# A change to a kernel

A Trainium2 kernel in raw Bass. Each change is traced through the code before it is run; then its result is given, and at the end why.

## The inputs

From the reference program:

~~~python
D_MODEL = 2048
BATCH = 1
SEQ = 256
DEPTH = 1
PLE_DIM = 256
ATTN_HEADS = 16
ATTN_KV_HEADS = 4
ATTN_HEAD_DIM = 64
ATTN_GROUP = ATTN_HEADS // ATTN_KV_HEADS
ATTN_Q_WIDTH = ATTN_HEADS * ATTN_HEAD_DIM
ATTN_KV_WIDTH = ATTN_KV_HEADS * ATTN_HEAD_DIM
WINDOW = 128
ATTN_BLOCK = 128
ROPE_THETA = 10000.0
HGRN_WIDTH = D_MODEL // 2
HGRN_EXPAND = 128
HGRN_HEADS = HGRN_WIDTH // HGRN_EXPAND
HGRN_DK = HGRN_EXPAND
HGRN_DV = HGRN_WIDTH // HGRN_HEADS
HGRN_CHUNK = 64
D_FF = ((8 * D_MODEL + 3 * 256 - 1) // (3 * 256)) * 256
RMS_EPS = 1e-6
IN_SIZES = (ATTN_Q_WIDTH, ATTN_KV_WIDTH, ATTN_KV_WIDTH,
            HGRN_HEADS * HGRN_DK, HGRN_HEADS * HGRN_DK, HGRN_HEADS * HGRN_DV, HGRN_HEADS * HGRN_DV,
            D_MODEL, D_MODEL)
IN_WIDTH = sum(IN_SIZES)
DEPTH_2 = 2
D_FOURIER = D_MODEL // 2
FOURIER_GROUPS = 8
FOURIER_GROUP_DIM = D_FOURIER // FOURIER_GROUPS
V_HEAD_DIM = 128
D_ATTN = D_MODEL // 2
N_HEADS = D_ATTN // V_HEAD_DIM
QK_NOPE_DIM = 128
def setup_inputs(seed=0):
    out = dict(first_inputs(seed))
    for name, value in second_inputs(seed + 1).items():
        if name != "x":
            out[name + "_2"] = value
    return out
def setup_inputs(seed=0):
    import zlib
    import numpy as np
    out = dict(_drawn_inputs(seed))
    spreads = {}
    factors = {'attn_sinks': 3.077,
     'hgrn_gnorm': 3.795,
     'g_mix_post': 3.887,
     'g_ffn_pre': 3.934,
     'g_ffn_post': 5.387,
     'g_ple_pre': 8.0,
     'g_ple_post': 5.672,
     'b_ada_2': 8.0,
     'q_norm_2': 8.0,
     'w_q_b_2': 4.884,
     'kv_norm_2': 8.0}
    for name, (base, spread) in spreads.items():
        noise = np.random.default_rng([zlib.crc32(name.encode()), seed]).standard_normal(out[name].shape)
        drawn = base * np.exp(spread * noise) if base else spread * noise
        out[name] = __import__('jax').numpy.asarray(drawn.astype(out[name].dtype))
    for name, factor in factors.items():
        out[name] = (out[name] * factor).astype(out[name].dtype)
    return out
~~~

## The kernel

This version passes the check below. Parts that the changes do not touch are left out, as marked.

~~~python
from collections import deque
from contextlib import ExitStack
from dataclasses import dataclass
import numpy as np
import concourse.bass as bass
from concourse import mybir
# ... lines 7 to 12 stand in the diff
P = 128
D = 2048
DFF = 5632
EPS = 1e-6
MAGIC = 12582912.0
ALPHA = 4.0 ** 0.25
TWO_PI = 2.0 * np.pi
C1 = 6.28125
# ... lines 21 to 24 left out
FPARTS = ((0, 4), (4, 8), (8, 11))
# ... lines 26 to 33 left out
def constants():
# ... lines 35 to 42 left out
    for n, L in enumerate(LEVELS):
# ... lines 44 to 47 left out
    half = 32
# ... lines 49 to 64 left out
class Block:
# ... lines 66 to 74 left out
    split: int = 0
# ... lines 76 to 82 left out
def plan():
    b = []
    def add(name, n, w, row0, nk, n0, nw, ph, pair0=0, **k):
# ... lines 86 to 96 left out
    for n in range(4):
        add("wo", n, "w_out", 0, 16, 512 * n, 512, "H2", evict="dve", split=4 if n == 3 else 0)
    for z, (p0, p1) in enumerate(FPARTS):
# ... lines 100 to 107 left out
    for n in range(4):
        add("pgate", n, "w_ple_gate", 0, 16, 512 * n, 512, "Y3", whole="hwx" if n == 0 else "",
            split=8 if n == 3 else 0)
    for l in range(2):
# ... lines 112 to 126 left out
        for n in range(4):
            add(f"wo{l}", n, f"w_out_2@{l}", 0, 16, 512 * n, 512, z5, evict="dve", split=8 if n == 3 else 0)
    return b
BLK = plan()
INDEX = {(b.name, b.n): i for i, b in enumerate(BLK)}
SLOTS = []
UNITS = []
for _i, _b in enumerate(BLK):
# ... lines 135 to 137 left out
    _c = _nu - _b.split
    SLOTS += [(_i, u, (0, 1)) for u in range(_c)]
    if _b.split:
        SLOTS += [(_i, u, (0,)) for u in range(_c, _nu)]
        _b.half = len(SLOTS) - 1
# ... lines 143 to 145 left out
def blk(name, n=0):
    return BLK[INDEX[name, n]]
def slot(name, n=0, u=0):
    return blk(name, n).first + u
# ... lines 150 to 155 left out
LENT = [("Y", -1, None, last_unit("qkv", 2), "Y1"),
        ("H", slot("pgate", 1), last_unit("pproj", 3), last_unit("pgate", 3), "H50"),
        ("H", slot("wo0", 1), last_unit("za0", 1), last_unit("wo0", 3), "H51"),
        ("H", slot("wo1", 1), last_unit("za1", 1), last_unit("wo1", 3), "")]
def most(t):
    if t < 8:
        return t + 2 + max(0, t - 4) // 2
    for b in BLK:
        if b.name == "wo0" and b.split and b.half < t <= b.last:
            return b.g0 + b.nk // 2 + 1 + (t == b.last)
        if b.split and not b.turned and b.half < t <= b.last:
# ... lines 167 to 170 left out
    place, at = [], {}
# ... lines 172 to 183 left out
        at[t] = []
# ... lines 185 to 200 left out
def modulation_after():
    mixing = [i for i, b in enumerate(BLK) if (b.name == "gates" and b.n >= 6) or b.name in ("wa", "wh", "gate", "up", "down")
              or b.name == "wo"]
    order = [BLK[i].g0 + u for i in mixing for u in range(BLK[i].nk // 2)]
    edge = order.index(last_unit("wo", 3))
    ok = [g for j, g in enumerate(order) if j >= 4 and not edge - 4 < j <= edge + 14 and j < len(order) - 4]
    out, n = {}, 0
    for j, g in enumerate(ok):
        m = -(-256 * (j + 1) // len(ok))
        out[g] = list(range(n, m))
        n = m
    assert n == 256
    return out
MOD_AFTER = modulation_after()
# ... lines 215 to 221 stand in the diff
    mod: int
    place: object
    prev: object
    why: str
ITEMS, ITEM_OF, MOD_ITEM, ITEMS_AT, WINDOW_LAST = [], {}, {}, {}, {}
def items():
    old = {}
    ring, now = deque(), None
    for t in range(-1, NS):
        ITEMS_AT[t] = []
        for g in SPLIT_AT[t]:
            for m in [-1] + MOD_AFTER.get(g, []):
# ... lines 234 to 245 left out
                ITEMS.append(Item(g if m < 0 else -1, m, key, old.get((key, p[2])), p[2]))
                old[key, p[2]] = i
# ... lines 248 to 255 left out
class Sig:
    def __init__(self, sem):
        self.sem, self.n, self.count, self.sure = sem, 0, {}, False
    def up(self, *key, by=1):
        self.n += by
        if self.sure:
            assert self.count[key] == self.n, key
        else:
            assert key not in self.count, key
        self.count[key] = self.n
        return self.sem, by
    def dma(self, *key):
        return self.up(*key, by=16)
    def at(self, *key):
        return self.sem, self.count[key] if self.sure else 0
    def name(self, *key):
        self.count[key] = self.n
# ... lines 273 to 290 left out
    def wait_ge(self, sem, v):
        if self.seen.get(id(sem), 0) < v:
            self.i.wait_ge(sem, v)
            self.seen[id(sem)] = v
# ... lines 295 to 433 left out
def program(nc, A, out):
    es = ExitStack()
    with es:
# ... lines 437 to 448 left out
        HH = sb("hh", [P, 16, 256], F32R)
        HL = sb("hl", [P, 16, 256], F32R)
        AH = sb("ah", [P, 16, 256], F32R)
        AL = sb("al", [P, 16, 256], F32R)
        AR = sb("arena", [P, 88 * 256])
        BANK = [es.enter_context(nc.psum_tensor(f"bank{i}", [P, 512], F32)) for i in range(8)]
        S = Sigs(lambda name: es.enter_context(nc.semaphore(name)))
        OPND = {"H": (HH, HL), "Y": (AH, AL)}
        bank_of = {}
        def kb(off, size):
            return AR[:, off * 256:(off + size) * 256]
        def two(off, size):
            return kb(off, size).rearrange("p (m n) -> p m n", m=2)
        def raw_at(place):
            kind, i = place
            return RAW[:, i, :] if kind == "raw" else kb(i, 4)
        def landed(place):
            return S.get(f"d_{place[0]}{place[1]}")
        def split_at(g):
# ... lines 468 to 470 left out
            hi, lo = OPND[op]
            ks = slice(4 * i, 4 * i + 4)
            return hi[:, ks, :].rearrange("p k t -> p (k t)"), lo[:, ks, :].rearrange("p k t -> p (k t)")
# ... lines 474 to 494 left out
        WP, WT, GB2 = ST[:, 144:146], kb(8, 1)[0:2, 128:256], kb(10, 6)[0:2, :]
# ... lines 496 to 498 left out
        ZERO = kb(58, 1)
# ... lines 500 to 502 left out
        LB8, LB1 = kb(13, 1)[:, 0:16].rearrange("p (a c) -> p a c", a=2), kb(13, 1)[:, 16:24]
        RW = kb(14, 2)
        LBR = kb(32, 8).rearrange("p (a n) -> p a n", a=2)
        JUNK = kb(58, 2)
        AQT = kb(56, 8).rearrange("p (b s t) -> p b s t", b=2, s=4)
        AKT = kb(64, 2).rearrange("p (b t) -> p b t", b=2)
        AV, TA, TB, TC = two(66, 2), two(40, 4), two(44, 4), two(68, 4)
        TQ_ = [TA, two(48, 4)]
        TKV, ON = two(52, 4), two(48, 8)
        QT, KT, BT = (kb(o, 8).rearrange("p (b m h t) -> p b m h t", b=2, m=2, h=4) for o in (0, 8, 16))
        V, HG = two(24, 8), two(32, 8)
        GA = two(40, 16)
        GB = [two(o, 4) for o in (56, 60, 0, 4)]
# ... lines 516 to 521 stand in the diff
        WF_ = [kb(o, 4).rearrange("p (g n) -> p g n", g=8) for o in (56, 53)]
        AB = kb(80, 8).rearrange("p (m g n) -> p m g n", m=2, g=8)
        TX, TT2 = [two(0, 4), two(4, 4)], [kb(8, 2), kb(10, 2)]
        FY, FZ, CU = two(12, 8), two(29, 8), kb(37, 5)[:, 0:8 * 129].rearrange("p (g n) -> p g n", g=8)
        NB = kb(45, 1)[0:8, 0:129]
        QN = kb(29, 8).rearrange("p (h t) -> p h t", h=8)
        QR = kb(20, 4).rearrange("p (h t) -> p h t", h=4)
        KR = kb(24, 1)
        VN, ZT = two(54, 8), two(80, 4)
        TQ, TRK, TS = two(0, 4), two(4, 4), two(8, 4)
        KN = kb(45, 8).rearrange("p (h t) -> p h t", h=8)
        QV, QA, QB = two(0, 4), two(4, 4), two(8, 4)
        YA = two(37, 8)
        ONE, GBC, PART = kb(9, 1)[:, 0:128], kb(9, 1)[:, 128:160].rearrange("p (k c) -> p k c", k=2), kb(9, 1)[:, 160:166]
        JG, JZ, ZG3 = kb(9, 1)[:, 176:192], kb(60, 2), kb(62, 2)
        JA, JV, W3 = kb(8, 2), kb(10, 2), kb(12, 2)
        PB = [kb(o, 2).rearrange("p (h k) -> p h k", h=2) for o in (25, 27)]
        PT2 = [kb(84, 2), kb(62, 2)]
        GW, LG, LB = kb(0, 8), kb(32, 8), kb(40, 8)
        Z, DG = two(16, 16), kb(8, 1)[0:16, 0:128]
        xd = A["x"].rearrange("b (m p) d -> p (b m) d", p=P)
        od = out.rearrange("b (m p) d -> p (b m) d", p=P)
        def att_s(half):
            return kb(72 + 8 * half, 4).rearrange("p (h k) -> p h k", h=4)
        def att_p(half):
            return kb(76 + 8 * half, 4)
# ... lines 548 to 550 left out
        def hg_e(b):
            return kb(64 + 4 * b, 4)
        def hg_s(b):
            return kb(72 + 4 * b, 4).rearrange("p (m h t) -> p m h t", m=2, h=4)
        def hg_at(off, m_step, L, l_size):
            return bass.AP(tensor=AR[:, :].tensor, offset=off, ap=[[88 * 256, P], [m_step, 2], [2 * L, 256 // L], [1, l_size]])
        def hg_cut(k, L):
            o = 256 * k
            return hg_at(o, 512 + L, L, L), hg_at(o + L, 512 - L, L, L), hg_at(o + L - 1, 513, L, 1)
        def hg_x(b):
            return kb(80 + 2 * b, 2).rearrange("p (h t) -> p h t", h=4)
        def hg_stat(b, k):
            return ST[:, 56 + 16 * b + 8 * k:56 + 16 * b + 8 * k + 8]
# ... lines 564 to 569 stand in the diff
        BEFORE = {"H2": last_unit("gates", 7), "Y2": last_unit("wh", 3), "H30": last_unit("wo", 3),
                  "H31": last_unit("down", 3), "H32": last_unit("down", 7), "H4": last_unit("down", 7),
                  "Y3": last_unit("up", 10), "Y40": last_unit("pgate", 3), "Y41": last_unit("wo0", 3),
                  "Y50": last_unit("vb0", 1), "Y51": last_unit("vb1", 1)}
        def before(ph, p):
            if (ph, p // 2) in OP_LENT:
                return OP_LENT[ph, p // 2]
            return BEFORE[f"Y4{ph[2]}" if ph[:2] == "Y5" and p < 4 else ph] if ph != "H1" else None
        def drive(eng, main, stages):
            live = []
            for t in range(-1, NS + 40):
# ... lines 581 to 592 left out
                for g in list(live):
                    try:
                        next(g)
# ... lines 596 to 603 left out
        def sp(e):
            i = e.i
            def item(n):
# ... lines 607 to 610 left out
                elif it.why == "hgrn":
                    e.wait_ge(*S.p_op.at("Y1", 7))
                    e.wait_ge(*S.v_hgrn.at(1, "n", 1))
                elif it.why == "merged":
                    e.wait_ge(*S.p_op.at("H2", 7))
# ... lines 616 to 626 left out
                i.dma_start(dst, src).then_inc(*landed(it.place).dma(n))
            def x_t(p):
                a, b = 512 * p if p else -XC, 512 * p + 512
                i.dma_start(AR[:, 40 * 256 + a:40 * 256 + b], A["x_t"][:, XC + a:XC + b]).then_inc(*S.get(f"d_xt{p}").dma())
            def x_nat(c):
                cs = slice(512 * c, 512 * c + 512)
                i.dma_start(X0[:, :, cs], xd[:, :, cs]).then_inc(*S.get(f"d_x{c}").dma())
# ... lines 634 to 646 left out
            i.dma_start(CST[:, 0:K_IF], A["k_cst"]).then_inc(*S.d_cst.dma())
            i.dma_start(SINK, A["attn_sinks"].partition_broadcast(P).rearrange("p a n -> p (a n)")).then_inc(*S.d_sink.dma())
            i.dma_start(GN, A["hgrn_gnorm"].partition_broadcast(P).rearrange("p a n -> p (a n)")).then_inc(*S.d_gn.dma())
            for n in range(10, len(ITEMS)):
                item(n)
            for m in range(2):
                for n in (3, 0, 1, 2) if m else range(4):
                    e.wait_ge(*S.v_ln.at(1, m, n))
                    i.dma_start(od[:, m, n * 512:(n + 1) * 512], XR[:, m, n * 512:(n + 1) * 512]).then_inc(*S.d_out.dma(m, n))
            e.wait_ge(*S.d_out.at(1, 2))
        def pool(e):
            i = e.i
            e.wait_ge(*S.a_op.at("H1", 3))
            i.dma_start(CCOL[:, :], A["c_col"]).then_inc(*S.d_ccol.dma())
            i.dma_start(BCOL[:, :], A["b_col"]).then_inc(*S.d_bcol.dma())
            i.dma_start(LB8, A["hgrn_lb_logits"].rearrange("a (p c) -> p a c", c=8)).then_inc(*S.d_lb8.dma())
# ... lines 663 to 670 left out
            def lb():
# ... lines 672 to 674 left out
                i.dma_start(A["lb_row"].rearrange("a (p c) -> p a c", c=8), LB8).then_inc(*S.d_lbw.dma())
                e.wait_ge(*S.d_lbw.at())
                for a in range(2):
                    i.dma_start(LBR[:, a, :], A["lb_row"][a:a + 1, :].partition_broadcast(P)
                                .rearrange("p a n -> p (a n)")).then_inc(*S.d_lbr.dma(a))
# ... lines 680 to 687 left out
            def wa(n):
                yield
                cs = slice(n * 512, (n + 1) * 512)
                e.wait_ge(*S.p_op.at("Y1", 7))
                e.wait_ge(*S.p_hgrn.at(1, "o", 1))
                i.dma_start(XR[:, :, cs], xd[:, :, cs]).then_inc(*S.get(f"d_xr{n}").dma())
# ... lines 694 to 701 left out
            def wo_root(m):
                e.wait_ge(*S.v_rms.at("wo", m))
# ... lines 704 to 716 left out
            def pn():
                e.wait_ge(*S.p_unit.at(last_unit("wo", 3)))
                e.wait_ge(*S.v_res.at("Y2", 3))
                i.dma_start(PN, A["p_t"]).then_inc(*S.d_pn.dma())
                yield
            def prefetch(l):
                if l == 0:
                    e.wait_ge(*S.v_op.at("H4", 7))
                    e.wait_ge(*S.v_item.at(WINDOW_LAST["merged"]))
                    e.wait_ge(*S.a_sq.at("Y3", 3, 1))
                else:
                    e.wait_ge(*S.p_mla.at(0, 1, 3, "o"))
                    e.wait_ge(*S.p_mla.at(0, 0, 3, "o"))
                    e.wait_ge(*S.p_op.at("Y50", 7))
                i.dma_start(CS_[l], A["k_cs"].rearrange("(k p) n -> p k n", p=P)).then_inc(*S.d_mix.dma(l, 0))
                i.dma_start(CC_[l], A["k_cc"]).then_inc(*S.d_mix.dma(l, 1))
                i.dma_start(WF_[l], A["w_fmix_2"][l].rearrange("g c d -> c g d")).then_inc(*S.d_mix.dma(l, 2))
# ... lines 734 to 740 left out
            def fourier(l):
# ... lines 742 to 744 left out
                i.dma_start(CU[64:65, 0::2, :], NB[1::2, :]).then_inc(*S.d_ny.dma(l, 0))
                i.dma_start(CU[0:1, 1::2, :], NB[0::2, :]).then_inc(*S.d_ny.dma(l, 1))
# ... lines 747 to 757 left out
            def gate_row(l):
# ... lines 759 to 761 left out
                i.dma_start(A["g_row"][l].rearrange("(r c) -> r c", c=P), DG).then_inc(*S.d_grow.dma(l))
                e.wait_ge(*S.d_grow.at(l))
                i.dma_start(GW, A["g_row"][l:l + 1, :].partition_broadcast(P).rearrange("p a n -> p (a n)")).then_inc(*S.d_gw.dma(l))
            def ln_rows(l):
                e.wait_ge(*S.p_op.at(f"Y5{l}", 7))
                e.wait_ge(*S.p_mla.at(l, 1, 3, "o"))
                if l == 0:
                    for k, name in enumerate(("ln_g_2", "ln_b_2")):
                        i.dma_start(GBC[:, k, :], A[name][0:1, :].rearrange("a (p c) -> (a p) c", c=16)).then_inc(*S.d_gb.dma(k))
                for k, name in enumerate(("ln_g_2", "ln_b_2")):
                    i.dma_start(GB2[k:k + 1, :], A[name][l:l + 1, 0:1536]).then_inc(*S.d_gw2.dma(l, k))
# ... lines 773 to 786 left out
        def pe(e):
# ... lines 788 to 806 left out
            def t_pair(ph, p, nat):
                four(bank((ph, p), S.v_op, ph, p), nat).then_inc(*S.p_op.up(ph, p))
# ... lines 809 to 819 left out
            def unit(t):
# ... lines 821 to 824 left out
                if t == bl.first and b >= 2:
                    e.wait_ge(*(S.v_ev if BLK[b - 2].evict == "dve" else S.a_ev).at(b - 2))
                hi, lo = pair_of(bl.ph, bl.pair0 + u)
                wh, wl = split_at(g)
                op, first, last = (bl.ph, bl.pair0 + u), u == 0, u == bl.nk // 2 - 1
                if bl.whole and u == 0:
                    for z in bl.whole:
# ... lines 832 to 836 left out
                        else:
                            e.wait_ge(*S.v_op.at(*op))
                        for q in range(2):
                            if z == "h" and q:
                                e.wait_ge(*S.a_op.at(*op))
# ... lines 842 to 845 left out
                    x.then_inc(*S.p_unit.up(g))
                    return
                e.wait_ge(*S.v_item.at(ITEM_OF[g]))
                e.wait_ge(*S.v_op.at(*op))
                if bl.turned:
# ... lines 851 to 856 left out
                    if 1 in ms:
                        x.then_inc(*S.p_unit.up(g))
# ... lines 859 to 866 left out
                if 1 in ms:
                    x.then_inc(*S.p_unit.up(g))
# ... lines 869 to 881 left out
            def att(half):
                s, pt = att_s(half), att_p(half)
                for kvb in range(2):
                    e.wait_ge(*S.a_q.at(kvb, 1))
                    e.wait_ge(*S.a_k.at())
                    for n in range(2):
# ... lines 888 to 918 left out
                        for g in range(4):
                            for kt in range(nb):
                                for r in (0, 64):
                                    p0 = (g * nb + kt) * P + r
# ... lines 923 to 946 left out
            def hq(b):
                yield
                yield
                e.wait_ge(*S.a_ev.at(INDEX["hq", b]))
# ... lines 951 to 953 left out
            def hgrn(b):
                E, s, x = hg_e(b), hg_s(b), hg_x(b)
                for n, L in enumerate((128,) + LEVELS):
# ... lines 957 to 985 left out
                e.wait_ge(*S.a_ev.at(INDEX["hv", b]))
# ... lines 987 to 1014 left out
                        t = tr(bk[:, j * P:(j + 1) * P], ADA[l][:, (3 * h + j) * P:(3 * h + j + 1) * P])
                    t.then_inc(*S.p_mod.up(l, h))
                    yield
            def res_pair(ph, p):
                e.wait_ge(*S.v_res.at(ph, p // 2))
                t_pair(ph, p, XR[:, :, p * 256:(p + 1) * 256])
            def up(c):
# ... lines 1022 to 1027 stand in the diff
                    yield
            def mix(l):
                e.wait_ge(*S.d_mix.at(l, 2))
                for g in range(2):
                    bk = bank(("mix", l, g), S.a_mix, l, g)
                    mm(bk[:, :].rearrange("p (g n) -> p g n", g=4), CC_[l][:, g * P:(g + 1) * P], WF_[l][:, g::2, :],
                       True, True).then_inc(*S.p_mix.up(l, g))
            def h_pair(l, p):
                e.wait_ge(*S.a_norm.at(l, p // 2))
                e.wait_ge(*S.v_norm.at(l, p // 2))
                ph, nat = f"H5{l}", TX[p // 2 % 2][:, :, p % 2 * 256:(p % 2 + 1) * 256]
                t_pair(ph, p, nat)
            def h_turn(l, p):
                e.wait_ge(*S.a_norm.at(l, p // 2))
                e.wait_ge(*S.v_norm.at(l, p // 2))
                ph, nat = f"H5{l}", TX[p // 2 % 2][:, :, p % 2 * 256:(p % 2 + 1) * 256]
                for q, sig in enumerate((S.v_aff, S.a_aff)):
                    bk = bank((ph, p, q), sig, l, p)
                    for m in range(2):
                        t = tr(bk[:, m * P:(m + 1) * P], nat[:, m, q * P:(q + 1) * P])
                    t.then_inc(*(S.p_op.up(ph, p) if q else S.p_opa.up(ph, p)))
# ... lines 1049 to 1074 left out
            def cq(l):
                yield
                yield
                e.wait_ge(*S.a_ev.at(INDEX[f"cq{l}", 0]))
# ... lines 1079 to 1081 left out
            def ckv(l):
                yield from range(3)
                e.wait_ge(*S.a_ev.at(INDEX[f"ckv{l}", 0]))
# ... lines 1085 to 1113 left out
            def mla(l, z):
                pt = PT2[z]
                for j in range(4):
                    if z == 0:
                        e.wait_ge(*S.a_qr.at(l, j // 2))
                        e.wait_ge(*S.a_ev.at(INDEX[f"qn{l}", j // 2]))
                        e.wait_ge(*S.a_ev.at(INDEX[f"kn{l}", j // 2]))
# ... lines 1121 to 1148 left out
                    e.wait_ge(*S.a_ev.at(INDEX[f"vb{l}", j // 2]))
# ... lines 1150 to 1181 left out
        def act(e):
# ... lines 1183 to 1190 left out
            def copy(o, x, scale=1.0):
                return f(o, x, ACTF.Copy, scale=scale)
            def acc(b, m, n=512):
                return BANK[2 * (b % 2) + m][:, 0:n]
            def ended(name, n=0):
                e.wait_ge(*S.p_unit.at(last_unit(name, n)))
                return INDEX[name, n]
            def high(t):
                for n in ITEMS_AT[t]:
                    it = ITEMS[n]
                    if it.unit >= 0:
# ... lines 1202 to 1204 left out
                        if PLACE[g][1] is not None:
                            e.wait_ge(*S.p_unit.at(PLACE[g][1]))
                        copy(split_at(g)[0][:, 0:w], raw_at(it.place)[:, 0:w]).then_inc(*S.a_hi.up(g))
            def split(ph, p, scale=None):
                hi = pair_of(ph, p)[0]
                e.wait_ge(*S.p_op.at(ph, p))
                if before(ph, p) is not None:
                    e.wait_ge(*S.p_unit.at(before(ph, p)))
                ps = BANK[bank_of[ph, p]][:, :].rearrange("p (k t) -> p k t", k=2)
                if scale is None:
                    copy(hi, ps).then_inc(*S.a_op.up(ph, p))
                else:
                    x = copy(hi[:, 0, :], ps[:, 0, :], scale=scale[0])
                    if p == 0:
                        x.then_inc(*S.a_tile.up(ph))
                    copy(hi[:, 1, :], ps[:, 1, :], scale=scale[1]).then_inc(*S.a_op.up(ph, p))
            def begin():
                e.wait_ge(*S.v_zero.at())
                copy(ZERO[:, 129:130], ZERO[:, 128:129]).then_inc(*S.a_pre.up())
            def x_split(p):
                hi = pair_of("H1", p)[0]
# ... lines 1226 to 1229 left out
                copy(hi[:, 1, :], XT[:, 2 * p + 1, :], scale=XCOL[:, 2 * p + 1:2 * p + 2]).then_inc(*S.a_op.up("H1", p))
# ... lines 1231 to 1252 left out
            def q(b):
# ... lines 1254 to 1259 left out
                for s in range(2):
                    e.wait_ge(*S.p_q.at(b, s))
                    copy(AQT[:, b, 2 * s:2 * s + 2, :].rearrange("p s t -> p (s t)"), BANK[bank_of["q", b, s]][:, :]).then_inc(*S.a_q.up(b, s))
                    yield
            def kv():
# ... lines 1265 to 1272 left out
                copy(AKT.rearrange("p b t -> p (b t)"), BANK[bank_of["k"]][:, :]).then_inc(*S.a_k.up())
            def att(half):
                s, pt = att_s(half), att_p(half)
                for kvb in range(2):
                    for n in range(2):
# ... lines 1278 to 1297 left out
                        copy(pt[:, 0:512], BANK[bank_of["t", half, kvb, n, 0]][:, :]).then_inc(*S.a_att.up(half, kvb, n, "c", 0))
# ... lines 1299 to 1365 left out
            def hgrn(b):
                E, x = hg_e(b), hg_x(b)
                for n in range(8):
# ... lines 1369 to 1373 left out
                    if n == 0:
                        e.wait_ge(*S.p_hgrn.at(b, 0))
                        e.wait_ge(*S.p_att.at(1, 1, 1, "o"))
                        copy(x.rearrange("p h t -> p (h t)"), BANK[bank_of["hg", b, 0]][:, :]).then_inc(*S.a_hgrn.up(b, "x"))
# ... lines 1378 to 1382 left out
                for m in range(2):
                    e.wait_ge(*S.p_hgrn.at(b, "o", m))
                    copy(O[:, m, :], BANK[bank_of["hgo", b, m]][:, :]).then_inc(*S.a_hgrn.up(b, "o", m))
                    yield
                yield from range(5)
                for p in range(2):
                    split("Y1", 4 + 2 * b + p)
                    yield
            def gates(n):
                z = ended("gates", n)
                if n < 4:
                    e.wait_ge(*S.p_op.at("Y1", 3))
# ... lines 1395 to 1404 left out
            def wh(n):
# ... lines 1406 to 1408 left out
                for p in range(2 * n, 2 * n + 2):
                    split("H2", p)
# ... lines 1411 to 1417 left out
            def wo(n):
                z = ended("wo", n)
                e.wait_ge(*S.v_add.at(0))
                for m in range(2):
                    square(JUNK, acc(z, m), SS[:, m, n:n + 1], S.a_sq, "wo", n, m)
                yield
            def wo_half():
                z = INDEX["wo", 3]
                e.wait_ge(*S.p_half.at(z))
                square(JUNK, acc(z, 0), SS[:, 0, 3:4], S.a_sq, "wo", 3, 0)
                yield
            def wo_end():
                z = ended("wo", 3)
                square(JUNK, acc(z, 1), SS[:, 1, 3:4], S.a_sq, "wo", 3, 1)
            def res_pair(ph, p):
                c = COL["ffn" if ph == "Y2" else "ple"] + 2 * p
                split(ph, p, [COLS[:, c:c + 1], COLS[:, c + 1:c + 2]])
            def after(ph, _):
                for n in range(4):
                    e.wait_ge(*S.v_res.at(ph, n))
                    e.wait_ge(*S.v_rms.at(*(("wo", 1) if ph == "Y2" else (ph,))))
# ... lines 1439 to 1443 left out
            def gate(c):
                z = ended("gate", c)
                e.wait_ge(*S.v_r1.at("Y2"))
                if c > 1:
                    e.wait_ge(*S.v_ev.at(INDEX["up", c - 2]))
                for m in range(2):
                    x = f(G_[c % 2][:, m, :], acc(z, m), ACTF.Silu, scale=R1[:, m:m + 1])
                x.then_inc(*S.a_ev.up(z))
# ... lines 1452 to 1461 stand in the diff
                cs = slice(n * 512, (n + 1) * 512)
                if part == 0:
                    z = ended("down", n)
                    e.wait_ge(*S.v_res.at("Y2", 3))
                    for m in range(2):
                        x = copy(YR[:, m, cs], acc(z, m))
                    x.then_inc(*S.a_ev.up(z))
                elif part == 2:
                    e.wait_ge(*S.v_ev.at(INDEX["down", 8 + n]))
                    for m in range(2):
                        square(JUNK, YR[:, m, cs], SS[:, m, n:n + 1], S.a_sq, "down", n, m)
                yield
            def pn_t():
                e.wait_ge(*S.d_pn.at())
                e.wait_ge(*S.p_unit.at(before("H4", 7)))
                copy(pair_of("H4", 7)[0], PN).then_inc(*S.a_op.up("H4", 7))
                yield
            def pproj(n):
                z = ended("pproj", n)
                e.wait_ge(*S.v_item.at(WINDOW_LAST["merged"]))
                for m in range(2):
                    x = copy(E_[:, m, n * 512:(n + 1) * 512], acc(z, m))
# ... lines 1484 to 1502 left out
            def pg_a(m):
                z, G = INDEX["pgate", 3], G_[1][:, m, :]
# ... lines 1505 to 1527 left out
            def row_pair(l):
                e.wait_ge(*S.p_lw.at(l))
                copy(WT, BANK[bank_of["lw", l]][0:2, 0:P]).then_inc(*S.a_lw.up(l))
# ... lines 1531 to 1533 left out
            def mix(l):
                for g in range(2):
# ... lines 1536 to 1541 left out
                    copy(AB[:, 0, g::2, :], ps)
                    copy(AB[:, 1, g::2, :], ps, scale=CST[:, K_SG + g:K_SG + g + 1]).then_inc(*S.a_mix.up(l, g))
            def norm(l, n):
                if n == 0:
                    e.wait_ge(*S.v_pre.at(l, "nm"))
                if n > 1:
                    e.wait_ge(*S.p_op.at(f"H5{l}", 2 * n - 3))
# ... lines 1549 to 1553 left out
            def h_free(ph, p):
                if before(ph, p) is not None:
                    e.wait_ge(*S.p_unit.at(before(ph, p)))
            def h_pair(l, p):
                ph = f"H5{l}"
                hi, (scale, bias) = pair_of(ph, p)[0], h_columns(l, p)
                e.wait_ge(*S.p_op.at(ph, p))
# ... lines 1561 to 1566 left out
                f(hi[:, 1, :], ps[:, 1, :], ACTF.Identity, scale=scale[1], bias=bias[1]).then_inc(*S.a_op.up(ph, p))
            def h_affine(l, p):
                ph, T = f"H5{l}", TT2[p % 2].rearrange("p (k t) -> p k t", k=2)
                scale, bias = h_columns(l, p)
                e.wait_ge(*S.p_op.at(ph, p))
                e.wait_ge(*S.v_op.at(ph, p - 2))
                f(T[:, 1, :], BANK[bank_of[ph, p, 1]][:, 0:256], ACTF.Identity, scale=scale[1], bias=bias[1]).then_inc(*S.a_aff.up(l, p))
            def h_split(l, p):
# ... lines 1575 to 1578 left out
                copy(pair_of(ph, p)[0], T).then_inc(*S.a_op.up(ph, p))
# ... lines 1580 to 1585 left out
            def fourier(l):
# ... lines 1587 to 1589 left out
                copy(NB, BANK[bank_of["ny", l]][0:8, 0:129]).then_inc(*S.a_ny.up(l))
                for j in range(4):
# ... lines 1592 to 1594 left out
                    copy(CU[64:P, 2 * j:2 * j + 2, :], ps[64:P, ::-1, 0:129]).then_inc(*S.a_four.up(l, j))
                    yield
            def cq(l):
                z = ended(f"cq{l}")
                e.wait_ge(*S.p_op.at(f"H5{l}", 7))
# ... lines 1600 to 1609 left out
            def ckv(l):
# ... lines 1611 to 1628 left out
                copy(KR, BANK[bank_of["kr", l]][:, 0:256]).then_inc(*S.a_kr.up(l))
# ... lines 1630 to 1655 left out
            def qr(l):
                z = ended(f"qr{l}")
                e.wait_ge(*S.p_op.at(f"Y4{l}", 5))
# ... lines 1659 to 1662 left out
                for b in range(2):
                    e.wait_ge(*S.p_qr.at(l, b))
                    copy(QR[:, 2 * b:2 * b + 2, :].rearrange("p j t -> p (j t)"), BANK[bank_of["qr", l, b]][:, :]).then_inc(*S.a_qr.up(l, b))
# ... lines 1666 to 1692 left out
            def gate_row(l):
                e.wait_ge(*S.p_dg.at(l))
                e.wait_ge(*S.p_qr.at(l, 1))
                copy(DG, BANK[bank_of["dg", l]][0:16, 0:P]).then_inc(*S.a_dg.up(l))
                yield
            def wo2(l, n):
                e.wait_ge(*S.p_op.at(f"Y5{l}", 7))
# ... lines 1700 to 1730 left out
        def dve(e):
            i = e.i
            def tt(o, a, b, op):
                return i.tensor_tensor(o, a, b, op)
# ... lines 1735 to 1747 left out
            def ended(name, n=0):
                e.wait_ge(*S.p_unit.at(last_unit(name, n)))
# ... lines 1750 to 1753 left out
            def held(t):
                for n in ITEMS_AT[t]:
                    it = ITEMS[n]
                    raw = raw_at(it.place)
                    if it.unit >= 0:
# ... lines 1759 to 1762 left out
                        tt(wl[:, 0:w], raw[:, 0:w], wh[:, 0:w].bitcast(F32), ALU.subtract).then_inc(*S.v_item.up(n))
# ... lines 1764 to 1773 left out
            def split(ph, p, scale=None):
                hi, lo = pair_of(ph, p)
                e.wait_ge(*S.a_op.at(ph, p))
                ps = BANK[bank_of[ph, p]][:, :].rearrange("p (k t) -> p k t", k=2)
                if scale is None:
                    tt(lo, ps, hi.bitcast(F32), ALU.subtract).then_inc(*S.v_op.up(ph, p))
                else:
                    stt(lo[:, 0, :], ps[:, 0, :], scale[0], hi[:, 0, :].bitcast(F32), ALU.mult, ALU.subtract)
                    stt(lo[:, 1, :], ps[:, 1, :], scale[1], hi[:, 1, :].bitcast(F32), ALU.mult, ALU.subtract).then_inc(*S.v_op.up(ph, p))
# ... lines 1783 to 1785 left out
            def x_split(p):
                hi, lo = pair_of("H1", p)
                e.wait_ge(*S.a_op.at("H1", p))
                stt(lo[:, 0, :], XT[:, 2 * p, :], XCOL[:, 2 * p:2 * p + 1], hi[:, 0, :].bitcast(F32), ALU.mult, ALU.subtract)
                stt(lo[:, 1, :], XT[:, 2 * p + 1, :], XCOL[:, 2 * p + 1:2 * p + 2], hi[:, 1, :].bitcast(F32), ALU.mult,
                    ALU.subtract).then_inc(*S.v_op.up("H1", p))
# ... lines 1792 to 1837 left out
            def q(b):
                yield
                e.wait_ge(*S.a_ev.at(INDEX["qkv", b]))
# ... lines 1841 to 1849 left out
            def kv():
                yield
                e.wait_ge(*S.a_ev.at(INDEX["qkv", 2]))
# ... lines 1853 to 1908 left out
            def lb():
                e.wait_ge(*S.d_lb8.at())
                then(tt(LB1, LB8[:, 0, :], LB8[:, 1, :], ALU.max), S.v_lb, "max")
                tt(LB8, LB8, LB1.unsqueeze(1).to_broadcast([P, 2, 8]), ALU.subtract).then_inc(*S.v_lb.up("sub"))
# ... lines 1913 to 1918 left out
            def hf(b):
                cs = slice(b * 512, (b + 1) * 512)
                yield
                e.wait_ge(*S.a_ev.at(INDEX["hf", b]))
# ... lines 1923 to 1935 left out
            def hgrn(b):
# ... lines 1937 to 1995 left out
                e.wait_ge(*S.a_ev.at(INDEX["hg", b]))
# ... lines 1997 to 2006 left out
            def wa(n):
                z = ended("wa", n)
                e.wait_ge(*S.a_ev.at(INDEX["gates", n]))
# ... lines 2010 to 2012 left out
                x.then_inc(*S.v_ev.up(z))
                yield
            def wh(n):
                z = ended("wh", n)
                e.wait_ge(*S.a_ev.at(INDEX["gates", 4 + n]))
# ... lines 2018 to 2022 left out
                e.wait_ge(*S.v_ev.at(INDEX["wa", n]))
# ... lines 2024 to 2029 left out
                for p in range(2 * n, 2 * n + 2):
                    split("H2", p)
# ... lines 2032 to 2043 left out
            def wo_row(n, m):
                cs = slice(n * 512, (n + 1) * 512)
                e.wait_ge(*S.a_sq.at("wo", n, m))
                e.wait_ge(*S.d_row.at("mix"))
                return tt(YR[:, m, cs], acc(INDEX["wo", n], m), GR[:, cs], ALU.mult)
            def wo(n):
# ... lines 2050 to 2053 left out
                x.then_inc(*S.v_ev.up(INDEX["wo", n]))
                yield
            def wo_root(m):
                o = SSUM[:, m:m + 1]
                e.wait_ge(*S.a_sq.at("wo", 3, m))
                then(red(o, SS[:, m:m + 1, :], ALU.add), S.v_rms, "wo", m, 0)
                ts(o, o, 1.0 / D, EPS, ALU.mult, ALU.add).then_inc(*S.v_rms.up("wo", m))
                then(wo_row(3, m), S.v_ev if m else S.v_evh, INDEX["wo", 3])
            def wo_add(n, m):
                cs = slice(n * 512, (n + 1) * 512)
                e.wait_ge(*S.get(f"d_xr{n}").at())
                e.wait_ge(*S.g_rms.at("wo", m))
# ... lines 2066 to 2075 left out
            def close(ph, _):
                e.wait_ge(*S.a_sq.at("down", 3, 1))
# ... lines 2078 to 2093 left out
            def res_pair(ph, p):
                c = COL["ffn" if ph == "Y2" else "ple"] + 2 * p
                split(ph, p, [COLS[:, c:c + 1], COLS[:, c + 1:c + 2]])
# ... lines 2097 to 2102 left out
                yield
                if ph == "Y3":
                    i.tensor_copy(XE, SSUM[:, 1:2])
                e.wait_ge(*S.g_rms.at(ph, 2))
                i.tensor_copy(R1, RSTD).then_inc(*S.v_r1.up(ph))
            def up(c):
                z = ended("up", c)
# ... lines 2110 to 2123 stand in the diff
            def down(n):
                part, n = divmod(n, 4)
                cs = slice(n * 512, (n + 1) * 512)
                if part:
                    z = ended("down", 4 * part + n)
                    if part == 1:
                        e.wait_ge(*S.a_ev.at(INDEX["down", n]))
                    else:
                        e.wait_ge(*S.v_ev.at(INDEX["down", 4 + n]))
                    for m in range(2):
                        x = tt(YR[:, m, cs], acc(z, m), YR[:, m, cs], ALU.add)
                    x.then_inc(*S.v_ev.up(z))
                yield
                if part == 2 and n < 3:
                    yield
                    e.wait_ge(*S.a_sq.at("down", n, 1))
# ... lines 2140 to 2143 left out
            def pn_t():
                hi, lo = pair_of("H4", 7)
                e.wait_ge(*S.a_op.at("H4", 7))
                tt(lo, PN, hi.bitcast(F32), ALU.subtract).then_inc(*S.v_op.up("H4", 7))
                yield
            def pgate(n):
                cs = slice(n * 512, (n + 1) * 512)
                yield
                e.wait_ge(*S.a_ev.at(INDEX["pgate", n]))
                e.wait_ge(*S.a_ev.at(INDEX["pproj", n]))
# ... lines 2154 to 2163 left out
            def pg_v():
# ... lines 2165 to 2169 left out
                stt(v, mv[:, 1:2], EPS, v, ALU.add, ALU.subtract).then_inc(*S.v_pre.up(0, 3))
            def pg_last():
                cs = slice(1536, 2048)
                e.wait_ge(*S.a_ev.at(INDEX["pgate", 3]))
# ... lines 2174 to 2188 left out
                then(tt(v, v, MV[:, 1, 0:1], ALU.subtract), S.v_pre, 0, "ve")
            def pg_a(m):
# ... lines 2191 to 2193 left out
                e.wait_ge(*(S.a_ev if m else S.a_evh).at(INDEX["pgate", 3]))
# ... lines 2195 to 2220 left out
            def norm(l, n):
                e.wait_ge(*(S.v_ln.at(0, 1, n) if l else S.v_sum.at("pg", 1, n)))
                if n > 1:
                    e.wait_ge(*S.p_op.at(f"H5{l}", 2 * n - 3))
# ... lines 2225 to 2229 left out
            def h_low(l, p):
                ph = f"H5{l}"
                hi, lo = pair_of(ph, p)
                e.wait_ge(*S.v_aff.at(l, p))
                e.wait_ge(*S.a_op.at(ph, p))
                tt(lo, TT2[p % 2].rearrange("p (k t) -> p k t", k=2), hi.bitcast(F32), ALU.subtract).then_inc(*S.v_op.up(ph, p))
            def h_pair(l, p):
                e.wait_ge(*S.a_op.at(f"H5{l}", p))
# ... lines 2238 to 2246 left out
            def u(l, n):
                yield
                e.wait_ge(*S.a_ev.at(INDEX[f"u{l}", n]))
# ... lines 2250 to 2267 left out
            def cq(l):
                e.wait_ge(*S.a_ev.at(INDEX[f"cq{l}", 0]))
# ... lines 2270 to 2302 left out
            def zf(l, n):
                yield
                e.wait_ge(*S.a_ev.at(INDEX[f"zf{l}", n]))
# ... lines 2306 to 2315 left out
            def za(l, n):
                yield
                e.wait_ge(*S.a_ev.at(INDEX[f"za{l}", n]))
# ... lines 2319 to 2329 left out
            def qr(l):
                yield
                e.wait_ge(*S.a_ev.at(INDEX[f"qr{l}", 0]))
# ... lines 2333 to 2396 left out
            def ln_k():
# ... lines 2398 to 2413 left out
                stt(CV, KC[:, 5:6], EPS, CV, ALU.add, ALU.subtract).then_inc(*S.v_lk.up(5))
                yield
            def ln_v():
# ... lines 2417 to 2421 left out
                stt(v, mv[:, 1:2], EPS, v, ALU.add, ALU.subtract).then_inc(*S.v_pre.up(1, 3))
# ... lines 2423 to 2547 left out
~~~

## The check

Each version is built for the chip and then run in the instruction-level simulator with its race detector on. The run must end, and the outputs must be finite and agree with the reference within bounds. A version can fail by a data race, a semaphore race, a deadlock, NaN or inf, wrong values, a read of memory that it has not written, or a refusal by the build. The simulator fills memory that was never written with NaN and refuses most reads of bytes that still belong to an earlier tile. The race detector takes semaphore waits and drains, with what follows from them, as order. Queue order serves between TensorE's matmuls and transposes, except in the row-tile case below; on another engine it does not order a compute instruction's write after an earlier compute instruction's read, whatever the distance. It also counts as data races, when nothing orders them, two engines on one PSUM bank and 32-partition quadrant, reads included; two matmuls from different row tiles of one tiling mode into one bank and quadrant; and two Pool instructions in which different Q7 cores both read or both write the same 16 partitions, the cores being counted from each operand's start partition. A wait on an engine's compute instruction covers its earlier compute instructions. Most reads of SBUF or PSUM bytes last written under another tensor's name are refused, padding included.

## Change 1, to the kernel above

~~~diff
--- before.py
+++ after.py
@@ -7,6 +7,7 @@
 F32 = mybir.dt.float32
 F32R = mybir.dt.float32r
 I32 = mybir.dt.int32
+U16 = mybir.dt.uint16
 ALU = mybir.AluOpType
 ACTF = mybir.ActivationFunctionType
 AX = mybir.AxisListType
@@ -215,7 +216,7 @@
 WINDOWS = [((16, 20, 24, 28), -1, 23, "start"),
            ((8, 12, 16, 20, 24, 28), slot("gates", 6) + 1, slot("wo", 0) - 2, "hgrn"),
            ((8, 12), slot("wo", 0) - 1, slot("gate", 0) - 1, "hgrn"),
-           ((40, 44, 48, 52, 60), slot("wo", 0) + 6, slot("down", 11) + 3, "merged")]
+           ((52, 60), slot("wo", 0) + 6, slot("down", 11) + 3, "merged")]
 @dataclass
 class Item:
     unit: int
@@ -516,6 +517,8 @@
         ADA = [kb(80, 3), kb(83, 3)]
         XR, YR, GR = two(64, 16), two(16, 16), kb(32, 8)
         G_, U_ = [two(0, 4), two(4, 4)], [two(8, 4), two(12, 4)]
+        TURNED, TURN = kb(40, 4), kb(44, 4).bitcast(U16)
+        HALVES = kb(48, 4).bitcast(U16)
         E_, PN = two(40, 16), kb(56, 2).rearrange("p (k t) -> p k t", k=2)
         CS_ = [kb(o, 3)[:, 0:2 * 258].rearrange("p (k n) -> p k n", k=2) for o in (61, 48)]
         CC_ = [kb(o, 1) for o in (60, 52)]
@@ -564,6 +567,13 @@
         def mla_stat(z, j, k):
             o = 166 + 12 * z + 6 * (j % 2) + 2 * k
             return ST[:, o:o + 2]
+        def last_pair(c):
+            z, p0 = next((z, a) for z, (a, b) in enumerate(FPARTS) if a <= c < b)
+            return f"H3{z}", 2 * (c - p0) + 1
+        def flat(half):
+            return TURN.rearrange("p (m z k t) -> p m z k t", m=2, z=2, k=4)[:, :, half, :, :]
+        def word(half):
+            return TURNED.bitcast(U16).rearrange("p (k m t z) -> p m k t z", k=4, m=2, z=2)[:, :, :, :, half]
         def pair_of(ph, p):
             hi, lo = OPND[ph[0]]
             return hi[:, 2 * p:2 * p + 2, :], lo[:, 2 * p:2 * p + 2, :]
@@ -1022,6 +1032,8 @@
                 yield
                 yield
                 z = next(z for z, (a, b) in enumerate(FPARTS) if a <= c < b)
+                if c < 10:
+                    return
                 e.wait_ge(*S.v_ev.at(INDEX["up", c]))
                 for p in range(2):
                     t_pair(f"H3{z}", 2 * (c - FPARTS[z][0]) + p, U_[c % 2][:, :, p * 256:(p + 1) * 256])
@@ -1452,10 +1464,34 @@
                 yield
             def up(c):
                 yield
-                yield
-                z = next(z for z, (a, b) in enumerate(FPARTS) if a <= c < b)
+                z, (p0, p1) = next((z, ab) for z, ab in enumerate(FPARTS) if ab[0] <= c < ab[1])
+                if c < 10:
+                    e.wait_ge(*S.v_ev.at(INDEX["up", c]))
+                    nat = U_[c % 2].bitcast(U16).rearrange("p m (n z) -> p m n z", z=2)
+                    for half in range(2):
+                        x = copy(HALVES.rearrange("p (m z n) -> p m z n", m=2, z=2)[:, :, half, :], nat[:, :, :, half])
+                    x.then_inc(*S.a_halves.up(c))
+                    e.wait_ge(*S.a_halves.at(c))
+                    if c:
+                        e.wait_ge(*S.v_word.at(c - 1))
+                    i.dma_start_transpose(TURN.rearrange("p (j t) -> p j t", t=P), HALVES).then_inc(*S.d_turn.dma(c))
+                    yield
+                    yield
+                    e.wait_ge(*S.d_turn.at(c))
+                    if c:
+                        e.wait_ge(*S.v_op.at(*last_pair(c - 1)))
+                    copy(word(0), flat(0)).then_inc(*S.a_word.up(c))
+                    yield
+                    q = 2 * (c - p0)
+                    e.wait_ge(*S.v_word.at(c))
+                    e.wait_ge(*S.a_word.at(c))
+                    e.wait_ge(*S.p_unit.at(before(f"H3{z}", q)))
+                    copy(OPND["H"][0][:, 2 * q:2 * q + 4, :].rearrange("p k t -> p (k t)"), TURNED).then_inc(*S.a_op.up(f"H3{z}", q + 1))
+                    S.a_op.name(f"H3{z}", q)
+                    return
+                yield
                 for p in range(2):
-                    split(f"H3{z}", 2 * (c - FPARTS[z][0]) + p)
+                    split(f"H3{z}", 2 * (c - p0) + p)
                     yield
             def down(n):
                 part, n = divmod(n, 4)
@@ -2110,14 +2146,26 @@
                 e.wait_ge(*S.a_ev.at(INDEX["gate", c]))
                 part = next(z for z, (a, b) in enumerate(FPARTS) if a <= c < b)
                 if c > 1:
-                    k = c - 2
-                    old = next(z for z, (a, b) in enumerate(FPARTS) if a <= k < b)
-                    e.wait_ge(*S.p_op.at(f"H3{old}", 2 * (k - FPARTS[old][0]) + 1))
+                    e.wait_ge(*S.a_halves.at(c - 2))
                 for m in range(2):
                     x = stt(U_[c % 2][:, m, :], acc(z, m), R1[:, m:m + 1], G_[c % 2][:, m, :], ALU.mult, ALU.mult)
                 x.then_inc(*S.v_ev.up(z))
                 yield
                 yield
+                if c < 10:
+                    yield
+                    e.wait_ge(*S.d_turn.at(c))
+                    if c:
+                        e.wait_ge(*S.a_op.at(*last_pair(c - 1)))
+                    i.tensor_copy(word(1), flat(1)).then_inc(*S.v_word.up(c))
+                    yield
+                    ph, q = last_pair(c)
+                    q -= 1
+                    e.wait_ge(*S.a_op.at(ph, q + 1))
+                    hi, lo = (t[:, 2 * q:2 * q + 4, :].rearrange("p k t -> p (k t)") for t in OPND["H"])
+                    tt(lo, TURNED, hi.bitcast(F32), ALU.subtract).then_inc(*S.v_op.up(ph, q + 1))
+                    S.v_op.name(ph, q)
+                    return
                 for p in range(2):
                     split(f"H3{part}", 2 * (c - FPARTS[part][0]) + p)
                     yield
~~~

### Trace

1. Hunks in order.
 - `U16` is a new dtype name.
 - The "merged" window drops places 40, 44 and 48 and keeps 52 and 60.
 - New arena views: `TURNED` kb(40,4) fp32, `TURN` kb(44,4) as u16, `HALVES` kb(48,4) as u16.
 - Helpers `last_pair`, `flat` and `word`.
 - PE `up`: for c < 10 no transposes, no `v_ev` wait, no `p_op`.
 - ACT `up`: halves copy (`a_halves`), DMA transpose (`d_turn`), low-half copy (`a_word`), one `hi` copy for two pairs (`a_op`).
 - DVE `up`: `U_` is guarded by `a_halves`; high-half copy (`v_word`); one subtraction for two pairs (`v_op`).

2. Space. 4 units of 256 fp32 are 4096 bytes. The views cover 40..44, 44..48 and 48..52, exactly the places withdrawn from the window, and the arena does not grow. Raw items at 52..56 and 60..64 do not touch them. `YR` is 16..32, `GR` 32..40, `PN` 56..58, `JUNK` 58..60, `XR` 64..80.

3. Index arithmetic. `U_[c % 2]` is [P,2,512] fp32, so u16 [P,2,1024], split (n z) with z=2. `HALVES` is (m z n), 2·2·512 = 2048 elements. The transpose output is [P,16,128], j = (m z k) with k = n//128, so `TURN[p, m, z, k, t]` holds half z of token m·128+t, feature k·128+p. `flat(half)` and `word(half)` are both [P,2,4,128]. `word` puts it at (k m t z), so fp32 word k·256+m·128+t is rebuilt, low half at z=0. The destination `hi[:, 2q:2q+4, :]` is (k, 256 tokens). For c=3, p0=0: q=6, k-tiles 12..15. For c=9, p0=8: q=2, k-tiles 4..7, `last_pair(9)` = ("H32", 3). It matches the old pairs q and q+1.

4. Are the copies exact? ScalarE and VectorE compute in fp32, but a u16 value is below 2^24, so conversion both ways is exact. All of it is in SBUF, so the rule on narrow PSUM writes does not apply. Each operand has at most three free dims. `TURNED` read as fp32 into F32R `hi` repeats the old rounding copy.

5. The transpose. The Trainium skill's DMA page wants an HWDGE issuer, an SBUF destination, a 2-byte element, partitions in multiples of 16 and 32-byte alignment: ACT issues it, with 128 partitions, at offset 44·1024 bytes. That page lists bf16 and fp16 as the 2-byte dtypes. Whether the builder takes u16 and this 3-D output is not printed; this stays a residual risk. Is there a second transposing stream? None is printed; all ten come from ACT, one at a time, since ACT waits `d_turn.at(c)` before going on.

6. `HALVES`. Written by two ACT copies; the second raises `a_halves`, and `e.wait_ge(*S.a_halves.at(c))` covers both before the DMA reads. At c+1 ACT overwrites it after having waited `d_turn.at(c)`. Closed.

7. `TURN`. The DMA at c overwrites what ACT `flat(0)` and DVE `flat(1)` read at c-1. DVE's read is covered by `v_word.at(c - 1)`. ACT's read precedes the instruction whose `a_halves` is waited, so it is covered too. At c=0 there is no earlier `TURN` reader.

8. `TURNED`, write after read. ACT `word(0)` at c waits `v_op.at(*last_pair(c - 1))`; DVE raised that after waiting `a_op` of the same pair, so both readers are finished. DVE `word(1)` waits `a_op.at(*last_pair(c - 1))`, which covers ACT's read only. Does anything order it after DVE's own subtraction at c-1? Queue order does not. The subtraction precedes the `stt` into `U_` for c, which raises `v_ev(up, c)`; ACT waits that before the halves copy, then issues the DMA, and DVE waits `d_turn.at(c)`. That chain closes it for c=1, 5 and 9 alike.

9. Do `word(0)` and `word(1)` collide? They are unordered, on two engines. ACT writes bytes 0–1 of each word, DVE bytes 2–3, so no byte is shared. A detector that took bounding ranges would object. Closed on bytes.

10. `TURNED`, read after write. ACT waits `v_word.at(c)` and `a_word.at(c)` before the `hi` copy. DVE waits `a_op.at(ph, q + 1)`, raised after both, so its own `word(1)` is covered as well.

11. `hi` and `lo` reuse. `before("H3z", q)` gives wo 3, down 3 or down 7, and ACT waits that `p_unit`. DVE writes `lo` after `a_op`, so it inherits that wait. PE waits `v_op.at(*op)`; `name` gives pair q the same count as pair q+1, a later threshold, which is safe.

12. `U_` reuse. For c > 1, DVE waits `a_halves.at(c - 2)`; the only reader at c-2 ≤ 8 is ACT's halves copy. c=10 asks for `a_halves(8)`, which exists. c=10 itself still uses `t_pair` and `split`, with `p_op` raised and waited under H32 pairs 4 and 5.

13. First use of 40..52. Earlier tenants include `GA` and, before it, attention and HGRN data such as `TA`, `TB` and `ON`. ACT's first `HALVES` write follows `v_ev(up, 0)`, after all earlier DVE work and, through `ended`, PE's. DVE's first `word(1)` inherits this from `d_turn(0)`. Last use: `pproj` writes `E_` 40..56 after `v_item(WINDOW_LAST["merged"])` and after ACT itself waited `d_turn(9)`. Those items run to down 11, later than c=9's subtraction in DVE order. The block order near `pproj` is left out, but the window end agrees with it.

14. Deadlock. Let up c end at slot e. DVE evicts at e; ACT does halves and DMA at e+1 and `word(0)` at e+3; DVE `word(1)` at e+3; ACT `hi` at e+4 needs `v_word` (e+3); DVE subtraction at e+4 needs that `a_op`. At e+3, `last_pair(c-1)` was finished about a gate and an up block earlier. If down follows up 3 at once, its pair 6 comes up around e+7, and nothing DVE awaits by e+4 lies past that. No cycle. Fewer window places only shorten prefetch; items are consumed in order.

15. Semaphores. DMA c+1 is issued only after ACT waited `d_turn(c)` and `v_word(c)`, and DVE raised the latter after its own `d_turn(c)` wait, so no early completion can fill DVE's wait. The two-pass `Sig` counts get one `up` per new key, and `name` repeats the same value. Printed waits on `p_op` of H3 are now reached only for c=10; any other would be in omitted lines.

16. Weighing. No fault is found in the printed lines. The riskiest new access is DVE's `word(1)` write over its own earlier read of `TURNED`; `e.wait_ge(*S.d_turn.at(c))` closes it through `v_ev` and the halves copy. What remains is acceptance of the u16 transpose and how finely the detector sees interleaved half-words. The forecast is a pass.

Verdict before the run: it passes the check (chance of passing: 76 in 100).

### Result

The version passed the check. It also gave the right result on a Trainium2 chip.

## Why change 1 passed

A near version failed with a data race:

~~~text
RaceCondition: Single-core race (core 0)
READ(arena) without proper synchronization with prior op WRITE(arena) which is Activation instruction #462, but this READ is only synchronized with Activation instructions through #460.
Prior Instruction I-3226 : ACT Activation wait:S[d_turn]>=16 out=[dt.uint16@arena_set+20480:[[45056, 128], [256, 2], [512, 4], [2, 128]]] in=[dt.uint16@arena_set+22528:[[45056, 128], [1024, 2], [1, 512]], 0, 1, 0] func=ActivationFunctionType.Copy  update:S[a_word]++1
[cut]
~~~

From that version to this one:

~~~diff
--- before.py
+++ after.py
@@ -1485,4 +1485,5 @@
                     q = 2 * (c - p0)
                     e.wait_ge(*S.v_word.at(c))
+                    e.wait_ge(*S.a_word.at(c))
                     e.wait_ge(*S.p_unit.at(before(f"H3{z}", q)))
                     copy(OPND["H"][0][:, 2 * q:2 * q + 4, :].rearrange("p k t -> p (k t)"), TURNED).then_inc(*S.a_op.up(f"H3{z}", q + 1))
~~~

The rule comes from the near version's message: on ACT, queue order does not make an instruction's write visible to a later read by the same engine. A wait or an explicit drain must cover it.

At c < 10, ACT writes the low halves with `copy(word(0), flat(0))` and then reads the whole of `TURNED` in the `hi` copy. `e.wait_ge(*S.v_word.at(c))` orders DVE's high halves. It does not cover ACT's own write, because DVE's `word(1)` waits only for `d_turn.at(c)` and the previous pair's `a_op`.

The near version lacked `e.wait_ge(*S.a_word.at(c))`. Its message names the write, Activation #462, with a u16 output in the arena and the update `S[a_word]++1`. It says the read was synchronized only through #460. Neither the message nor the printed lines identify #460; it comes before the write, so no wait reached #462. The message cuts off the reader's text; the `hi` copy is the likely reader, since the added wait stands just before it.

With the wait, the read is ordered after both half writes. DVE's subtraction inherits both through `a_op.at(ph, q + 1)`. Reuse one trip later is ordered by `v_op.at(*last_pair(c - 1))` on ACT, and on DVE by the chain from `v_ev` through `a_halves` and the DMA to `d_turn`.

The trace in hindsight. The forecast was right. Step 10 decided it: it names both `v_word.at(c)` and `a_word.at(c)` before the `hi` copy, and the second is the line the near version lacked. Step 8 closed the write-after-read on DVE by the chain through `v_ev`.

The run settles the doubts of step 5, whether the u16 transpose builds, and of step 9, whether interleaved half-words count as a collision in the detector; the chip run also gave the right result with the u16 transpose.

Step 13 on the order near `pproj`, and the slot counts in step 14, rested partly on left-out lines.

To carry over. When an ACT or DVE instruction in raw Bass reads a buffer that two engines filled in parts, check for a wait on the reader's own earlier write as well as on the other engine's.
